# A change to a kernel

A Trainium2 kernel in raw Bass. Each change is traced through the code before it is run; then its result is given, and at the end why.

## The inputs

From the reference program:

~~~python
D_MODEL = 1024
BATCH = 1
SEQ = 4096
DEPTH = 1
DEC_BATCH = 1
DEC_SEQ = 32
PAST_LEN = 4096
CHUNK = 64
D_MIX = D_MODEL
D_A = D_MIX // 2
D_B = D_MIX - D_A
CONV_A = 3
CONV_B = 31
RMS_EPS = 1e-6
LN_EPS = 1e-5
D_IN = 4 * D_A + 3 * D_B
SPLITS = [D_A, 2 * D_A, 3 * D_A, 4 * D_A, 4 * D_A + D_B, 4 * D_A + 2 * D_B]
kernel_name = "hybrid_shortconv_conformerconv_stream_step"
_drawn_inputs = setup_inputs
def setup_inputs(seed: int = 0) -> dict:
    key = jax.random.key(seed)
    ks = jax.random.split(key, 14)
    f32 = jnp.float32
    return {
        "x_prompt": jax.random.normal(ks[0], (BATCH, SEQ, D_MODEL), f32),
        "x_sample": jax.random.normal(ks[1], (DEC_BATCH, DEC_SEQ, D_MODEL), f32),
        "state_conv_a": jax.random.normal(ks[2], (DEPTH, DEC_BATCH, CONV_A - 1, D_A), f32),
        "state_conv_b": 0.5 * jax.random.normal(ks[3], (DEPTH, DEC_BATCH, CONV_B - 1, D_B), f32),
        "norm_g": 1.0 + 0.02 * jax.random.normal(ks[4], (DEPTH, D_MODEL), f32),
        "w_in": jax.random.normal(ks[5], (DEPTH, D_MODEL, D_IN), f32) * D_MODEL ** -0.5,
        "conv_a_w": jax.random.normal(ks[6], (DEPTH, CONV_A, D_A), f32) * CONV_A ** -0.5,
        "conv_b_w": jax.random.normal(ks[7], (DEPTH, CONV_B, D_B), f32) * CONV_B ** -0.5,
        "conv_b_bias": 0.02 * jax.random.normal(ks[8], (DEPTH, D_B), f32),
        "ln_b_g": 1.0 + 0.02 * jax.random.normal(ks[9], (DEPTH, D_B), f32),
        "ln_b_b": 0.02 * jax.random.normal(ks[10], (DEPTH, D_B), f32),
        "w_out": jax.random.normal(ks[11], (DEPTH, D_MIX, D_MODEL), f32) * D_MIX ** -0.5,
        "final_norm_g": 1.0 + 0.02 * jax.random.normal(ks[12], (D_MODEL,), f32),
    }
def setup_inputs(seed=0):
    import zlib
    import numpy as np
    out = dict(_drawn_inputs(seed))
    spreads = {}
    factors = {'conv_b_bias': 6.37, 'ln_b_g': 8.0, 'ln_b_b': 8.0, 'final_norm_g': 2.888}
    for name, (base, spread) in spreads.items():
        noise = np.random.default_rng([zlib.crc32(name.encode()), seed]).standard_normal(out[name].shape)
        drawn = base * np.exp(spread * noise) if base else spread * noise
        out[name] = __import__('jax').numpy.asarray(drawn.astype(out[name].dtype))
    for name, factor in factors.items():
        out[name] = (out[name] * factor).astype(out[name].dtype)
    return out
~~~

## The kernel

This version passes the check below. Parts that the changes do not touch are left out, as marked.

~~~python
import concourse.bass as bass
from concourse import mybir
from contextlib import ExitStack
F32 = mybir.dt.float32
F32R = mybir.dt.float32r
I32 = mybir.dt.int32
ALU = mybir.AluOpType
ACT = mybir.ActivationFunctionType
P = 128
D = 1024
KC = D // P
DA = 512
JT = DA // P
SEQ, SAMPLE = 4096, 32
KA, KB = 3, 31
HA, HB = KA - 1, KB - 1
RMS_EPS, LN_EPS = 1e-6, 1e-5
RMS_SCALE = D ** -0.5
PASSES = 2
BLOCKS = 9
TB = 460
PAD = BLOCKS * TB - SEQ - SAMPLE
S0, P0 = PAD, PAD + SAMPLE
TOK = BLOCKS * TB
STAT_COLS = 4
STAT_ROWS = TB // STAT_COLS
VW = HB + SAMPLE + HB + (TB - P0)
VH = VW - TB - HB
UW = HA + TB
UH0 = UW - (HA + SAMPLE + HA + TB - P0)
ACCW = VW - HB
AC0 = ACCW - TB
TILES = [("g", 0), ("a", 0), ("g", 1), ("a", 1), ("zb", 0), ("zb", 1), ("h", 0), ("c", 0),
         ("b", 0), ("z", 0), ("h", 1), ("c", 1), ("b", 1), ("z", 1)]
SECTION = {"h": 0, "b": 1, "c": 2, "z": 3, "a": 4, "g": 5, "zb": 6}
M = len(TILES)
AT = {t: m for m, t in enumerate(TILES)}
ACT_TILES = [m for m, (k, _) in enumerate(TILES) if k in ("g", "zb", "h", "z")]
PROJ_BANKS = 7
STAT_BANK = 7
SLOT = 2 * D
LEAD = 3
EARLY = 8
def splits_at(p, i, m):
    if not isinstance(i, int):
        return None
    if p == 0 and i == 0:
        return (0, m + LEAD) if 0 <= m and m + LEAD < M else None
    if i == 0:
        return (p, EARLY + m) if 0 <= m and EARLY + m < M else None
    if i == BLOCKS - 1:
        return (p + 1, m - 2) if 2 <= m < 2 + EARLY else None
    return None
LN_AT = {"centre": 3, "square_sums": 5, "var_low": 6, "normalise": 7, "gate": 11, "b_low": 13}
TAPS = [(0, k) for k in range(13)]
_a, _b = [(1, k) for k in range(KB)], [(0, k) for k in range(13, KB)]
for _k in range(KB):
    TAPS.append(_a[_k])
    if _k < len(_b):
        TAPS.append(_b[_k])
NT = len(TAPS)
TAP_AT = {t: x for x, t in enumerate(TAPS)}
TAP_STOPS = {1: 13, 3: 22, 4: 29, 5: 36, 6: 43, 7: 45, 8: 48, 9: 50, 10: 54, 11: 57, 12: NT}
SQUARE_AT = {0: 0, 1: 1}
RSTD_AT = 7
SCALE_AT = [{8: 0, 9: 1}, {2: 0, 3: 1}]
HIGH_AT = [{10: 0, 11: 1}, {4: 0, 5: 1}]
LOW_AT = [{11: 0, 12: 1}, {5: 0, 6: 1}]
HALF = KC // 2
OB = 512
RT = OB // P
OBLOCKS = SEQ // OB
LN_OPS = 18
SAMPLE_ROWS = SEQ // P
RSQRT_SEED = 1597463007.0
def build_program(nc, A):
    ctx = ExitStack()
    with ctx:
        def sb(name, shape, dt=F32, scope=ctx):
            return scope.enter_context(nc.sbuf_tensor(name, shape, dt))
        def sb_two(name, shape, scope=ctx):
            with ExitStack() as short:
                split = sb(name, shape, F32R, short)
            return split, sb(f"{name}_f32", shape, F32, scope)
        def sem(name):
            return ctx.enter_context(nc.semaphore(name))
        conv_d = nc.dram_tensor("conv_spill", [DA, TOK], F32).ap()
        zb_d = nc.dram_tensor("zb_spill", [DA, TOK], F32).ap()
        outa_d = nc.dram_tensor("outa_spill", [DA, TOK], F32).ap()
        rstd_d = nc.dram_tensor("rstd_spill", [1, BLOCKS * P * STAT_COLS], F32).ap()
        W, W_f32 = sb_two("w_split", [P, 12 * SLOT])
        raw = sb("w_raw", [P, 2, D])
        ident = sb("ident", [P, P])
        mean_w, mean_w_f32 = sb_two("mean_w", [P, P])
        gain = sb("gain", [P, KC])
        wb = sb("conv_b_taps", [P, JT, KB])
        bias_b = sb("conv_b_bias_sb", [P, JT])
        wa = sb("conv_a_taps", [P, JT, KA])
        hist_b = sb("hist_b", [P, JT, HB])
        hist_a = sb("hist_a", [P, JT, HA])
        ln_g = sb("ln_g", [P, JT])
        ln_b = sb("ln_b", [P, JT])
        minus_half = sb("minus_half", [P, 1])
        eps = sb("rms_eps", [P, 1])
        ones = sb("ones", [P, 1])
        x_var = sb("x_mean_square_eps", [P, STAT_COLS])
        x_rs = sb("x_rstd_columns", [P, STAT_COLS])
        ssq = sb("row_mean_sq", [P, 2])
        mean_sq = sb("row_mean_sq_eps", [P, 2])
        rstd = sb("rstd", [P, 2])
        early = ExitStack()
        xT0, xT0_f32 = sb_two("xT0", [P, 2, KC, TB], early)
        spread = sb("rstd_spread", [P, TB], F32, early)
        sb("early_gap", [P, 4 * OB - TB], F32, early)
        W2 = sb("w_split_2", [P, 2 * SLOT], F32R, early)
        xT1, xT1_f32 = sb_two("xT1", [P, 2, KC, TB], early)
        xT, xT_f32 = [xT0, xT1], [xT0_f32, xT1_f32]
        v = sb("v", [P, 2, VW], F32, early)
        u = sb("u", [P, 2, UW], F32, early)
        tmp = sb("gates", [P, 2, TB], F32, early)
        acc = sb("conv_b_acc", [P, 2, ACCW], F32, early)
        szb = sb("szb", [P, TB], F32, early)
        ca = sb("conv_a_acc", [P, TB], F32, early)
        early.close()
# ... lines 125 to 131 left out
        def slot(m):
            t, n = (W, m) if m < 12 else (W2, m - 12)
            return t[:, n * SLOT:n * SLOT + D], t[:, n * SLOT + D:(n + 1) * SLOT]
        mix1, mix1_f32 = (t[:, 8 * SLOT:12 * SLOT].rearrange("p (l e t) -> p l e t", l=2, t=OB)
                          for t in (W, W_f32))
        MIX = [mix1, mix2[:, :, :, :]]
        MIX_F32 = [mix1_f32, mix2_f32[:, :, :, :]]
        ps = ctx.enter_context(nc.psum_tensor("ps", [P, 8, 512], F32))
        def x_stats(N):
            if isinstance(N, int) and N == 0:
                return ps[0:STAT_ROWS, 0:STAT_COLS, 0]
            return ps[0:STAT_ROWS, STAT_BANK, 0:STAT_COLS]
        def chunks_of(q, part, a, b):
            return xT_f32[q][:, part, a:b, :]
        def half_of(q, h, part):
            return chunks_of(q, part, HALF * h, HALF * (h + 1))
        QUARTERS = [(2 * r, 2 * r + 2) for r in range(4)]
        def out_pair(s):
            return ps[:, 2 * s:2 * s + 2, :].rearrange("p b t -> p (b t)")
        const_in = sem("const_in")
        ready0 = sem("pool_consts_ready")
# ... lines 153 to 179 left out
        gated = sem("gated_steps")
        conv_out = sem("conv_out")
        conv_out0 = sem("conv_out_sample")
        zb_out = sem("zb_out")
        outa_out = sem("outa_out")
# ... lines 185 to 209 left out
        def by_vector(c):
            return c < M * PASSES and c % 2 == 0
        def by_scalar(c):
            return LEAD <= c < M * PASSES and c % 2 == 0
        SCALED_BY_SCALAR = [c for c in range(M * PASSES) if by_scalar(c)]
        def weight_split(c):
            if by_vector(c):
                return w_lo_v, c // 2 + 1
            in_passes = M * PASSES
            return w_lo_p, c // 2 + 1 if c < in_passes else in_passes // 2 + c - in_passes + 1
        def need(eng, s, value):
            if not (isinstance(value, int) and value <= 0):
                eng.wait_ge(s, value)
        def v_count(p, i, j):
            return 20 * p + 2 * (j + 1) if first(i) else 20 * p + 3 + 2 * i + j
        STEP = {"u": (2, 1), "taps": (5, 4), "b": (7, 5), "out": (9, 6)}
        def gated_count(p, i, j, what, back=0):
            if first(i):
                return 114 * p + 9 * j + STEP[what][0] - back
            return 114 * p + 6 + 12 * i + 6 * j + STEP[what][1] - back
        def gated_count_before(p, i, j, what):
            if first(i):
                return gated_count(p - 1, BLOCKS - 1, j, what) if p else 0
            return 114 * p + 12 * i - 6 + 6 * j + STEP[what][1]
        def edge_count(p, i):
            return 21 * p + 5 if first(i) else 21 * p + 5 + 2 * i
        def first(i):
            return isinstance(i, int) and i == 0
        def run_blocks(eng, block, peeled=1):
            for p in range(PASSES):
                pairs = (BLOCKS - peeled) // 2 - 1
                for i in range(peeled):
                    block(p, i, i + BLOCKS * p, (BLOCKS * p + i) % 2)
                with eng.Fori(0, pairs) as it:
                    for o in range(2):
                        i = 2 * it + (peeled + o)
                        block(p, i, i + BLOCKS * p, (BLOCKS * p + peeled + o) % 2)
                for i in range(peeled + 2 * pairs, BLOCKS):
                    block(p, i, i + BLOCKS * p, (BLOCKS * p + i) % 2)
        def following(p, i):
            return (p + 1, 0) if isinstance(i, int) and i == BLOCKS - 1 else (p, i + 1)
        LAST = PASSES * BLOCKS - 1
        def last(n):
            return isinstance(n, int) and n == LAST
        def ln_cols(L):
            return S0 if is_last(L) else P0 + L * OB
        def ln_width(L):
            return P if is_last(L) else OB
        def run_steps(eng, step):
            for L in (0, 1):
                step(L, L % 2)
            with eng.Fori(0, (OBLOCKS - 4) // 2) as it:
                for o in range(2):
                    step(2 * it + (2 + o), o)
            for L in range(OBLOCKS - 2, OBLOCKS + 1):
                step(L, L % 2)
        def row_tiles(L):
            if is_last(L):
                return [(SAMPLE_ROWS, 0, SAMPLE)]
            return [(RT * L + r, r % 2, P) for r in range(RT)]
        def more(L, ahead):
            return not (isinstance(L, int) and L + ahead > OBLOCKS)
        def is_last(L):
            return isinstance(L, int) and L == OBLOCKS
        def ln_event(L, k):
            return LN_OPS * L + k
        block = ctx.enter_context(nc.Block())
        @block.sync
        def _(sp):
            chan = lambda t: t.rearrange("(j p) k -> p j k", p=P)
            consts = [(wb[:, :, :], chan(A["conv_b_w"])), (wa[:, :, :], chan(A["conv_a_w"])),
                      (hist_b[:, :, :], chan(A["state_conv_b"])), (hist_a[:, :, :], chan(A["state_conv_a"])),
                      (bias_b[:, :], A["conv_b_bias"]),
                      (ln_g[:, :], A["ln_b_g"]), (ln_b[:, :], A["ln_b_b"])]
            def load_x(i, q, h):
                src = A["xT"][i, :, h]
                sp.dma_start(half_of(q, h, 1), src.rearrange("p (k t) -> p k t", t=TB)).then_inc(x_in[h], 16)
            def send_rstd(i, N):
                sp.wait_ge(x_rstd, N + 1)
                dst = rstd_d[0, bass.ds(P * STAT_COLS * i, TB)].rearrange("(r c) -> r c", c=STAT_COLS)
                sp.dma_start(dst, x_rs[0:STAT_ROWS, :]).then_inc(x_rstd_out, 16)
            def spread_rstd(p, i, N):
                columns = bass.ds(P * STAT_COLS * i, TB)
                if p == 0:
                    sp.wait_ge(x_rstd_out, 16 * (N + 1))
                else:
                    sp.wait_ge(x_scaled, 2 * N)
                sp.dma_start(spread[:, :], rstd_d[:, columns].to_broadcast([P, TB])
                             ).then_inc(x_spread, 16)
            def load_w(p, m):
                c = M * p + m
                if c >= 2:
                    sp.wait_ge(*weight_split(c - 2))
                if p < PASSES:
                    k, j = TILES[m]
                    src = A["w_in"][SECTION[k] * JT + 2 * p + j]
                else:
                    src = A["w_out"][P * m:P * (m + 1), :]
                sp.dma_start(raw[:, c % 2, :], src).then_inc(w_in_s[c % 2], 16)
            def spill(dram, p, j, nj=1):
                return dram[P * (2 * p + j):P * (2 * p + j + nj), :].rearrange("(j p) t -> p j t", p=P)
            def store_conv(p, i, n):
                sp.wait_ge(taps_done, NT * n + NT)
                dst = spill(conv_d, p, 0, 2)
                if first(i):
                    sp.dma_start(dst[:, :, S0:P0], acc[:, :, 0:SAMPLE]).then_inc(conv_out0, 16)
                    sp.dma_start(dst[:, :, P0:TB], acc[:, :, AC0 + P0:]).then_inc(conv_out, 16)
                else:
                    sp.dma_start(dst[:, :, bass.ds(TB * i, TB)], acc[:, :, AC0:]).then_inc(conv_out, 16)
            def store_zb(p, i, n, j):
                sp.wait_ge(act_evac, 8 * n + 3 + j)
                sp.dma_start(spill(zb_d, p, j)[:, 0, bass.ds(TB * i, TB)], szb[:, :]).then_inc(zb_out, 16)
            def store_outa(p, i, n, j):
                sp.wait_ge(gated, gated_count(p, i, j, "out"))
                sp.dma_start(spill(outa_d, p, j)[:, 0, bass.ds(TB * i, TB)], tmp[:, 1, :]).then_inc(outa_out, 16)
            def store_states(p, i, kind):
                vs, us = (HB + SAMPLE - HB, UH0 + SAMPLE) if kind == "sample" else (VW - HB, UW - HA)
                sp.wait_ge(v_ready, v_count(p, i, 1))
                sp.dma_start(spill(A[f"new_b_{kind}"], p, 0, 2), v[:, :, vs:vs + HB]).then_inc(state_out, 16)
                sp.wait_ge(gated, gated_count(p, i, 1, "u"))
                sp.dma_start(spill(A[f"new_a_{kind}"], p, 0, 2), u[:, :, us:us + HA]).then_inc(state_out, 16)
            def load_cb(L, s):
                if not isinstance(L, int) or L >= 2:
                    sp.wait_ge(ln, ln_event(L - 2, LN_OPS))
                w = ln_width(L)
                src = conv_d.rearrange("(j p) t -> p j t", p=P)[:, :, bass.ds(ln_cols(L), w)]
                sp.dma_start(cb[s][:, :, 0:w], src).then_inc(cb_in[s], 16)
            def load_mix(L, s):
                if not isinstance(L, int) or L >= 2:
                    sp.wait_ge(out_done, RT * (L - 1))
                w = ln_width(L)
                for at, dram, arrived in ((0, outa_d, oa_in), (JT, zb_d, zt_in)):
                    if isinstance(L, int) and L == 0:
                        sp.wait_ge(projected, M * LAST + (9 if at == 0 else 10))
                    src = dram.rearrange("(j p) t -> p j t", p=P)[:, :, bass.ds(ln_cols(L), w)]
                    sp.dma_start(MIX_F32[s][:, 0, at:at + JT, 0:w], src).then_inc(arrived[s], 16)
            def proj_block(p, i, n, q):
                nxt = following(p, i)
                for m in range(-1, M):
                    w = splits_at(p, i, m + 1)
                    if w:
                        load_w(*w)
                    if m == -1 and not last(n):
                        need(sp, projected, M * n)
                        for h in range(2):
                            load_x(nxt[1], 1 - q, h)
                    if m == RSTD_AT and nxt[0] == 0:
                        send_rstd(nxt[1], n + 1)
                    if m == (-1 if nxt[0] else RSTD_AT + 1) and not last(n):
                        spread_rstd(*nxt, n + 1)
                    if m == 1 and not first(i):
                        store_conv(p, i - 1, n - 1)
                    if m == -1 and last(n):
                        sp.wait_ge(projected, M * LAST)
                        sp.wait_ge(conv_out, 16 * (LAST - 1))
                        sp.wait_ge(conv_out0, 16 * PASSES)
                        load_cb(0, 0)
                    if m == 3 and last(n):
                        load_cb(1, 1)
                        sp.dma_start(fgain[:, :], A["final_norm_g"].to_broadcast([P, D])).then_inc(fg_in, 16)
                    if m == AT["z", 0] and last(n):
                        sp.wait_ge(zb_out, 32 * (LAST + 1))
                        sp.wait_ge(outa_out, 32 * LAST)
# ... lines 373 to 375 left out
                    if m in (AT["z", 0], AT["z", 1]):
                        store_outa(p, i, n, int(m == AT["z", 1]))
                if first(i):
                    store_states(p, i, "sample")
                if isinstance(i, int) and i == BLOCKS - 1:
                    store_states(p, i, "prompt")
                    if not last(n):
                        store_conv(p, i, n)
            load_x(0, 0, 0)
# ... lines 385 to 387 left out
            load_w(0, 1)
            for dst, src in consts:
                sp.dma_start(dst, src).then_inc(const_in, 16)
            send_rstd(0, 0)
            load_w(0, 2)
            run_blocks(sp, proj_block, peeled=3)
            def rows_of(R, name):
                if isinstance(R, int) and R == SAMPLE_ROWS:
                    return A[f"{name}_sample"]
                return A[f"{name}_prompt"][bass.ds(P * R, P), :]
            def load_residual(R, s, rows):
                need(sp, h_done, R - 1)
                src = rows_of(R, "x")
                sp.dma_start(raw[0:rows, s, :], src).then_inc(res_in[s], 16)
            def store_y(R, s, rows):
                sp.wait_ge(y_done, R + 1)
                sp.dma_start(rows_of(R, "y"), hrow[0:rows, s, :]).then_inc(y_out[s], 16)
            def step(L, s):
                if isinstance(L, int) and L == 1:
                    store_conv(PASSES - 1, BLOCKS - 1, LAST)
                    sp.wait_ge(conv_out, 16 * (LAST + 1))
                if more(L, 2):
                    load_cb(L + 2, s)
                for r, (R, rs, rows) in enumerate(row_tiles(L)):
                    if not is_last(L):
                        sample = isinstance(R, int) and R + 1 == SAMPLE_ROWS
                        load_residual(R + 1, (rs + 1) % 2, SAMPLE if sample else P)
# ... lines 415 to 421 left out
            load_mix(1, 1)
            sp.wait_ge(conv_out, 16 * LAST)
            sp.wait_ge(state_out, 64 * PASSES)
            run_steps(sp, step)
# ... lines 426 to 428 left out
        def _(pool):
# ... lines 430 to 437 left out
            def row_rstd(r, rows, count):
                pool.wait_ge(h_sumsq, count)
                pool.tensor_tensor(mean_sq[0:rows, r:r + 1], ssq[0:rows, r:r + 1], eps[0:rows, :],
                                   ALU.add).then_inc(h_ms, 1)
                pool.wait_ge(h_ms, count)
                pool.tensor_tensor(rstd[0:rows, r:r + 1], mean_sq[0:rows, r:r + 1],
                                   minus_half[0:rows, :], ALU.pow).then_inc(h_rstd, 1)
            def x_sum_step(N, q, step):
                if step:
                    pool.wait_ge(x_sum, 4 * (N - 1) + step)
                else:
                    pool.wait_ge(x_sq, 2 * N + 2)
                to, of, k = [(0, 4, 2), (2, 6, 2), (0, 2, 2), (0, 1, 1)][step]
                sq = xT_f32[q][:, 0]
                pool.tensor_tensor(sq[:, to:to + k], sq[:, to:to + k], sq[:, of:of + k], ALU.add).then_inc(x_sum, 1)
            def x_row_rstd(N):
                pool.wait_ge(x_ms, N + 1)
                need(pool, x_rstd_out, 16 * N)
                pool.tensor_tensor(x_rs[0:STAT_ROWS, :], x_var[0:STAT_ROWS, :],
                                   minus_half[0:STAT_ROWS, :].to_broadcast([STAT_ROWS, STAT_COLS]),
                                   ALU.pow).then_inc(x_rstd, 1)
            def x_scale(N, q, a, b):
                pool.wait_ge(x_in[a // HALF], 16 * (N + 1))
                if isinstance(N, int) and N == 0:
                    pool.wait_ge(x_spread0, 2)
                else:
                    pool.wait_ge(x_spread, 16 * N)
                raw_x = chunks_of(q, 1, a, b)
                pool.tensor_tensor(raw_x, raw_x, spread[:, :].unsqueeze(1).to_broadcast([P, b - a, TB]),
                                   ALU.mult).then_inc(x_scaled, 1)
            def scale_w(p, m):
                c = M * p + m
                pool.wait_ge(w_in_s[c % 2], 16 * (c // 2 + 1))
                w = raw[:, c % 2, :].rearrange("p (k c) -> p k c", k=KC)
                pool.tensor_tensor(w, w, gain[:, :].unsqueeze(2).to_broadcast([P, KC, P]),
                                   ALU.mult).then_inc(w_scaled, 1)
            def weight_low(p, m):
                c = M * p + m
                pool.wait_ge(w_hi, c + 1)
                hi, lo = slot(m)
                pool.tensor_tensor(lo, raw[:, c % 2, :], hi.bitcast(F32), ALU.subtract).then_inc(w_lo_p, 1)
            def sums(L, s):
                w = ln_width(L)
                pool.wait_ge(cb_in[s], 8 * (L - s) + 16)
                if not isinstance(L, int) or L >= 1:
                    pool.wait_ge(ln, ln_event(L - 1, 16))
                pool.tensor_tensor(ta[:, :, 0:w], cb[s][:, 0:2, 0:w], cb[s][:, 2:4, 0:w],
                                   ALU.add).then_inc(ln_sum, 1)
                pool.wait_ge(ln_sum, 2 * L + 1)
                pool.tensor_tensor(ta[:, 0, 0:w], ta[:, 0, 0:w], ta[:, 1, 0:w], ALU.add).then_inc(ln_sum, 1)
            def sum_low(L):
                w = ln_width(L)
                pool.wait_ge(ln_sum_hi, L + 1)
                pool.tensor_tensor(ta_split[:, 0, 0:w], ta[:, 0, 0:w], ta_split[:, 1, 0:w].bitcast(F32),
                                   ALU.subtract).then_inc(ln_sum_lo, 1)
            def a_low(L, s):
                w = ln_width(L)
                pool.wait_ge(a_hi, L + 1)
                pool.tensor_tensor(MIX[s][:, 0, 0:JT, 0:w], MIX_F32[s][:, 0, 0:JT, 0:w],
                                   MIX[s][:, 1, 0:JT, 0:w].bitcast(F32), ALU.subtract).then_inc(a_lo, 1)
            def proj_block(p, i, n, q):
                for m in range(-1, M):
                    w = splits_at(p, i, m)
                    if w and not by_vector(M * w[0] + w[1]):
                        weight_low(*w)
                    w = splits_at(p, i, m + 1)
                    if w and w[0] < PASSES and not by_scalar(M * w[0] + w[1]):
                        scale_w(*w)
                    if not last(n):
                        if 1 <= m <= 4 and following(p, i)[0] == 0:
                            x_sum_step(n + 1, 1 - q, m - 1)
# ... lines 509 to 511 left out
                        if m in scale_at:
                            h = scale_at[m]
                            x_scale(n + 1, 1 - q, HALF * h, HALF * (h + 1))
                    if last(n) and m == 1:
                        sums(0, 0)
                        sum_low(0)
                    if last(n) and m == M - 4:
                        sums(1, 1)
                        sum_low(1)
                    if last(n) and m == M - 2:
                        a_low(0, 0)
            pool.wait_ge(gain_in, 16)
# ... lines 524 to 531 left out
            def step(L, s):
                for r, (R, rs, rows) in enumerate(row_tiles(L)):
                    row_rstd(rs, rows, R + 1)
                    if r == 0 and more(L, 1):
                        a_low(L + 1, 1 - s)
                    if r == 1 and more(L, 2):
                        sums(L + 2, s)
                        sum_low(L + 2)
            run_steps(pool, step)
        @block.scalar
        def _(act):
            def square(N, q, h):
                act.wait_ge(x_in[h], 16 * (N + 1))
                act.activation(half_of(q, h, 0), half_of(q, h, 1), ACT.Square,
                               scale=RMS_SCALE).then_inc(x_sq, 1)
            def x_mean_square(N):
                act.wait_ge(x_stat, N + 1)
                act.activation(x_var[0:STAT_ROWS, :], x_stats(N), ACT.Identity,
                               bias=eps[0:STAT_ROWS, :]).then_inc(x_ms, 1)
            def high(N, q, h):
                act.wait_ge(x_scaled, 2 * N + h + 1)
                act.activation(xT[q][:, 0, HALF * h:HALF * (h + 1), :], half_of(q, h, 1), ACT.Copy).then_inc(x_hi, 1)
            def high_first(r):
                act.wait_ge(*[(x_scaled0, 1), (x_scaled0, 2), (x_scaled, 1), (x_scaled, 2)][r])
                a, b = QUARTERS[r]
                act.activation(xT[0][:, 0, a:b, :], chunks_of(0, 1, a, b), ACT.Copy).then_inc(x_hi, 1)
# ... lines 558 to 572 left out
            def evacuate(p, i, n, q, m):
                kind, j = TILES[m]
                e = ACT_TILES.index(m)
                act.wait_ge(projected, M * n + m + 1)
                bank = ps[:, m % PROJ_BANKS, 0:TB]
                if kind == "g":
                    if j == 0:
                        need(act, gated, gated_count_before(p, i, 1, "u"))
                    else:
                        need(act, outa_out, 32 * n)
                    act.activation(tmp[:, j, :], bank, ACT.Sigmoid).then_inc(act_evac, 1)
                elif kind == "zb":
                    need(act, zb_out, 32 * n + 16 * j)
                    act.activation(szb[:, :], bank, ACT.Silu).then_inc(act_evac, 1)
                elif kind == "h":
# ... lines 588 to 598 left out
            def mixed_a_high(L, s):
                w = ln_width(L)
                act.wait_ge(oa_in[s], 8 * (L - s) + 16)
                if isinstance(L, int) and L == 0:
                    act.wait_ge(projected, M * LAST + 11)
                act.activation(MIX[s][:, 1, 0:JT, 0:w], MIX_F32[s][:, 0, 0:JT, 0:w],
                               ACT.Copy).then_inc(a_hi, 1)
            def squares(L, s):
                w = ln_width(L)
                act.wait_ge(ln, ln_event(L, 1))
                act.activation(tb[:, :, 0:w], cb[s][:, 0:2, 0:w], ACT.Square).then_inc(ln_sq, 1)
                act.wait_ge(ln_mean, L + 1)
                act.activation(ta[:, :, 0:w], cb[s][:, 2:4, 0:w], ACT.Square).then_inc(ln_sq, 1)
            def sum_high(L):
                w = ln_width(L)
                act.wait_ge(ln_sum, 2 * L + 2)
                act.activation(ta_split[:, 1, 0:w], ta[:, 0, 0:w], ACT.Copy).then_inc(ln_sum_hi, 1)
            def var_high(L):
                w = ln_width(L)
                act.wait_ge(ln, ln_event(L, 3))
                act.activation(tb_split[:, 1, 0:w], tb[:, 0, 0:w], ACT.Copy).then_inc(ln_var_hi, 1)
            def silus(L, s):
                w = ln_width(L)
                act.wait_ge(ln, ln_event(L, 16))
                for j in range(JT):
                    act.activation(cb[s][:, j, 0:w], cb[s][:, j, 0:w], ACT.Silu, scale=ln_g[:, j:j + 1],
                                   bias=ln_b[:, j:j + 1]).then_inc(ln_silu, 1)
            def mixed_b_high(L, s):
                w = ln_width(L)
                act.wait_ge(ln, ln_event(L, 17))
                if isinstance(L, int) and L == 0:
                    act.wait_ge(projected, M * LAST + 12)
                act.activation(MIX[s][:, 1, JT:, 0:w], cb[s][:, :, 0:w], ACT.Copy).then_inc(b_hi, 1)
            first_ln = {LN_AT["centre"]: [squares], LN_AT["normalise"] + 2: [silus],
                        M - 3: [mixed_a_high], M - 2: [mixed_b_high]}
            def proj_block(p, i, n, q):
                for m in range(-1, M):
                    w = splits_at(p, i, m)
                    if w:
                        weight_high(*w)
                    if m in ACT_TILES:
                        evacuate(p, i, n, q, m)
                    if last(n):
                        for what in first_ln.get(m, []):
                            what(0, 0)
                        if m in (1, M - 4):
                            sum_high(int(m > 1))
                        if m == LN_AT["square_sums"]:
                            var_high(0)
                        continue
                    nxt = following(p, i)
                    if m in SQUARE_AT and nxt[0] == 0:
                        square(n + 1, 1 - q, SQUARE_AT[m])
                    if m == RSTD_AT and nxt[0] == 0:
                        x_mean_square(n + 1)
                    if m in HIGH_AT[nxt[0]]:
                        high(n + 1, 1 - q, HIGH_AT[nxt[0]][m])
            square(0, 0, 0)
            square(0, 0, 1)
            act.wait_ge(ready0, 5)
            x_mean_square(0)
            weight_high(0, 0)
            act.wait_ge(x_spread0, 1)
            act.activation(spread[:, :], ps[:, STAT_BANK, 0:TB], ACT.Copy).then_inc(x_spread0, 1)
            weight_high(0, 1)
            for r in range(4):
                high_first(r)
            weight_high(0, 2)
            run_blocks(act, proj_block)
            def row_square(R, s, rows):
                act.wait_ge(h_done, R + 1)
                act.activation(out_pair(2)[0:rows, :], hrow[0:rows, s, :], ACT.Square, scale=RMS_SCALE,
                               accum_out=ssq[0:rows, s:s + 1]).then_inc(h_sumsq, 1)
            def step(L, s):
                for r, tile in enumerate(row_tiles(L)):
                    if r == 0 and more(L, 1):
                        squares(L + 1, 1 - s)
                        var_high(L + 1)
                    row_square(*tile)
                    if more(L, 1) and r < 3:
                        (mixed_a_high, silus, mixed_b_high)[r](L + 1, 1 - s)
                    if more(L, 2) and r == 1:
                        sum_high(L + 2)
            run_steps(act, step)
        @block.vector
        def _(dve):
            def low(N, q, h):
                dve.wait_ge(x_hi, 2 * N + h + 3)
                take_low(q, HALF * h, HALF * (h + 1))
            def take_low(q, a, b):
                dve.tensor_tensor(xT[q][:, 1, a:b, :], chunks_of(q, 1, a, b),
                                  xT[q][:, 0, a:b, :].bitcast(F32), ALU.subtract).then_inc(x_lo, 1)
            def weight_low(p, m):
                c = M * p + m
                dve.wait_ge(w_hi, c + 1)
                hi, lo = slot(m)
                dve.tensor_tensor(lo, raw[:, c % 2, :], hi.bitcast(F32), ALU.subtract).then_inc(w_lo_v, 1)
            def window_edges(p, i, n):
                need(dve, taps_done, NT * n)
                if first(i):
                    js = slice(2 * p, 2 * p + 2)
                    need(dve, state_out, 64 * p)
                    dve.tensor_copy(v[:, :, 0:HB], hist_b[:, js, :]).then_inc(edges, 1)
                    dve.memset(v[:, :, HB + SAMPLE:2 * HB + SAMPLE], 0.0).then_inc(edges, 1)
                    dve.tensor_copy(u[:, :, UH0:UH0 + HA], hist_a[:, js, :]).then_inc(edges, 1)
                    dve.memset(u[:, :, UH0 + HA + SAMPLE:P0 + HA], 0.0).then_inc(edges, 1)
                    dve.memset(u[:, :, 0:UH0], 0.0).then_inc(edges, 1)
                else:
                    dve.wait_ge(state_out, 64 * p + 32)
                    dve.tensor_copy(v[:, :, VH:VH + HB], v[:, :, VW - HB:VW]).then_inc(edges, 1)
                    dve.tensor_copy(u[:, :, 0:HA], u[:, :, UW - HA:UW]).then_inc(edges, 1)
            def make_v(p, i, n, q, j):
                if j == 0:
                    dve.wait_ge(edges, edge_count(p, i))
                dve.wait_ge(act_evac, 8 * n + 1 + j)
                dve.wait_ge(projected, M * n + AT["a", j] + 1)
                bank = AT["a", j] % PROJ_BANKS
                parts = [(HB, S0, SAMPLE), (VH + HB + P0, P0, TB - P0)] if first(i) else [(VH + HB, 0, TB)]
                for at, c, w in parts:
                    dve.tensor_tensor(v[:, j, at:at + w], ps[:, bank, c:c + w], tmp[:, j, c:c + w],
                                      ALU.mult).then_inc(v_ready, 1)
            def tap(p, i, n, x):
                j, k = TAPS[x]
                a, w = (0, ACCW) if first(i) else (AC0, TB)
                window, dst = v[:, j, a + k:a + k + w], acc[:, j, a:a + w]
                jj = 2 * p + j
                if k == 0:
                    if j == 0:
                        need(dve, conv_out, 16 * n)
                        if not first(i) or p:
                            dve.wait_ge(conv_out0, 16 * (p + (not first(i))))
                    dve.wait_ge(v_ready, v_count(p, i, j))
                    dve.tensor_scalar(dst, window, wb[:, jj, 0:1], bias_b[:, jj:jj + 1], ALU.mult,
                                      ALU.add).then_inc(taps_done, 1)
                else:
                    dve.wait_ge(taps_done, NT * n + TAP_AT[j, k - 1] + 1)
                    dve.scalar_tensor_tensor(dst, window, wb[:, jj, k:k + 1], dst, ALU.mult,
                                             ALU.add).then_inc(taps_done, 1)
            def conv_a(p, i, n, q, j):
                dve.wait_ge(act_evac, 8 * n + (5 if j == 0 else 7))
                dve.wait_ge(projected, M * n + AT["c", j] + 1)
                bank = AT["c", j] % PROJ_BANKS
                parts = [(UH0 + HA, S0, SAMPLE), (HA + P0, P0, TB - P0)] if first(i) else [(HA, 0, TB)]
                need(dve, gated, gated_count(p, i, j, "u", back=len(parts)))
                for at, c, w in parts:
                    dve.tensor_tensor(u[:, j, at:at + w], ps[:, bank, c:c + w], tmp[:, 0, c:c + w],
                                      ALU.mult).then_inc(gated, 1)
                jj = 2 * p + j
                for k in range(KA):
                    dve.wait_ge(gated, gated_count(p, i, j, "taps", back=KA - k))
                    if k == 0:
                        dve.tensor_scalar(ca[:, :], u[:, j, 0:TB], wa[:, jj, 0:1], None,
                                          ALU.mult).then_inc(gated, 1)
                    else:
                        dve.scalar_tensor_tensor(ca[:, :], u[:, j, k:k + TB], wa[:, jj, k:k + 1],
                                                 ca[:, :], ALU.mult, ALU.add).then_inc(gated, 1)
            def halves(i):
                return [(UH0, S0, SAMPLE), (P0, P0, TB - P0)] if first(i) else [(0, 0, TB)]
            def gate_b(p, i, n, q, j):
                dve.wait_ge(projected, M * n + AT["b", j] + 1)
                dve.wait_ge(gated, gated_count(p, i, j, "taps"))
                bank = AT["b", j] % PROJ_BANKS
                for a, c, w in halves(i):
                    dve.tensor_tensor(ca[:, a:a + w], ps[:, bank, c:c + w], ca[:, a:a + w],
                                      ALU.mult).then_inc(gated, 1)
            def gate_z(p, i, n, q, j):
                dve.wait_ge(act_evac, 8 * n + (6 if j == 0 else 8))
                dve.wait_ge(gated, gated_count(p, i, j, "b"))
                for a, c, w in halves(i):
                    dve.tensor_tensor(tmp[:, 1, c:c + w], ca[:, a:a + w], tmp[:, 1, c:c + w],
                                      ALU.mult).then_inc(gated, 1)
            serve = {AT["a", 0]: (make_v, 0), AT["a", 1]: (make_v, 1), AT["c", 0]: (conv_a, 0),
                     AT["b", 0]: (gate_b, 0), AT["z", 0]: (gate_z, 0), AT["c", 1]: (conv_a, 1),
                     AT["b", 1]: (gate_b, 1), AT["z", 1]: (gate_z, 1)}
            tap_stops_last = {1: 8, 3: 13, 4: 19, 5: 25, 6: 31, 7: 35, 8: 40, 9: 42, 10: 46}
            def chained(L, k, instruction):
                need(dve, ln, ln_event(L, k - 1))
                instruction().then_inc(ln, 1)
            def centre(L, s):
                w = ln_width(L)
                dve.wait_ge(ln_mean, L + 1)
                mean = ps[:, STAT_BANK, 0:w].unsqueeze(1).to_broadcast([P, JT, w])
                chained(L, 1, lambda: dve.tensor_tensor(cb[s][:, :, 0:w], cb[s][:, :, 0:w], mean, ALU.subtract))
            def square_sums(L, s):
                w = ln_width(L)
                dve.wait_ge(ln_sq, 2 * L + 2)
                chained(L, 2, lambda: dve.tensor_tensor(tb[:, :, 0:w], tb[:, :, 0:w], ta[:, :, 0:w], ALU.add))
                chained(L, 3, lambda: dve.tensor_tensor(tb[:, 0, 0:w], tb[:, 0, 0:w], tb[:, 1, 0:w], ALU.add))
            def var_low(L, s):
                w = ln_width(L)
                dve.wait_ge(ln_var_hi, L + 1)
                chained(L, 4, lambda: dve.tensor_tensor(tb_split[:, 0, 0:w], tb[:, 0, 0:w],
                                                        tb_split[:, 1, 0:w].bitcast(F32), ALU.subtract))
            def normalise(L, s):
                w = ln_width(L)
                var, y, t = ps[:, STAT_BANK, 0:w], ta[:, 0, 0:w], ta[:, 1, 0:w]
                dve.wait_ge(ln_var, L + 1)
                chained(L, 5, lambda: dve.tensor_scalar(y, var, LN_EPS, None, ALU.add))
                chained(L, 6, lambda: dve.tensor_scalar(y.bitcast(I32), y.bitcast(I32), -0.5, RSQRT_SEED,
                                                        ALU.mult, ALU.add))
                for k in range(3):
                    chained(L, 7 + 3 * k, lambda: dve.scalar_tensor_tensor(t, y, -0.5, y, ALU.mult, ALU.mult))
                    chained(L, 8 + 3 * k, lambda: dve.scalar_tensor_tensor(t, var, LN_EPS, t, ALU.add, ALU.mult))
                    chained(L, 9 + 3 * k, lambda: dve.scalar_tensor_tensor(y, t, 1.5, y, ALU.add, ALU.mult))
                yb = y.unsqueeze(1).to_broadcast([P, JT, w])
                chained(L, 16, lambda: dve.tensor_tensor(cb[s][:, :, 0:w], cb[s][:, :, 0:w], yb, ALU.mult))
            def gate(L, s):
                w = ln_width(L)
                dve.wait_ge(zt_in[s], 8 * (L - s) + 16)
                dve.wait_ge(ln_silu, 4 * L + 4)
                chained(L, 17, lambda: dve.tensor_tensor(cb[s][:, :, 0:w], cb[s][:, :, 0:w],
                                                         MIX_F32[s][:, 0, JT:, 0:w], ALU.mult))
            def b_low(L, s):
                w = ln_width(L)
                dve.wait_ge(b_hi, L + 1)
                chained(L, 18, lambda: dve.tensor_tensor(MIX[s][:, 0, JT:, 0:w], cb[s][:, :, 0:w],
                                                         MIX[s][:, 1, JT:, 0:w].bitcast(F32), ALU.subtract))
            first_ln = {LN_AT["centre"]: [centre], LN_AT["square_sums"]: [square_sums],
                        LN_AT["var_low"]: [var_low], LN_AT["normalise"]: [normalise], LN_AT["gate"]: [gate],
                        LN_AT["b_low"]: [b_low]}
            taps_left = []
            def take_taps(L, count):
                if isinstance(L, int) and L == 0:
                    for x in taps_left[:count]:
                        tap(PASSES - 1, BLOCKS - 1, LAST, x)
                    del taps_left[:count]
            def proj_block(p, i, n, q):
                done = 0
                stops = tap_stops_last if last(n) else TAP_STOPS
                window_edges(p, i, n)
                for m in range(M):
                    w = splits_at(p, i, m)
                    if w and by_vector(M * w[0] + w[1]):
                        weight_low(*w)
                    if not last(n) and m in LOW_AT[following(p, i)[0]]:
                        low(n + 1, 1 - q, LOW_AT[following(p, i)[0]][m])
                    if last(n):
                        for what in first_ln.get(m, []):
                            what(0, 0)
# ... lines 838 to 841 left out
                    done = max(done, stops.get(m, done))
                if not last(n):
                    for x in range(done, NT):
                        tap(p, i, n, x)
# ... lines 846 to 854 left out
            dve.wait_ge(x_spread0, 2)
            for a, b in QUARTERS[0:2]:
                part = chunks_of(0, 1, a, b)
                dve.tensor_tensor(part, part, spread[:, :].unsqueeze(1).to_broadcast([P, 2, TB]),
                                  ALU.mult).then_inc(x_scaled0, 1)
            for r, (a, b) in enumerate(QUARTERS):
                dve.wait_ge(x_hi, r + 1)
                take_low(0, a, b)
            weight_low(0, 2)
            dve.wait_ge(ready0, 6)
            dve.tensor_copy(mean_w[:, :], mean_w_f32[:, :]).then_inc(mean_w_ready, 1)
            dve.wait_ge(const_in, 112)
            run_blocks(dve, proj_block)
            def add_residual(R, s, rows):
                dve.wait_ge(out_done, R + 1)
                dve.wait_ge(res_in[s], 8 * (R - s) + 16)
                need(dve, y_out[s], 8 * (R - s))
                dve.tensor_tensor(hrow[0:rows, s, :], out_pair(s)[0:rows, :], raw[0:rows, s, :],
                                  ALU.add).then_inc(h_done, 1)
            def finish_rows(R, s, rows):
                dve.wait_ge(h_rstd, R + 1)
                dve.scalar_tensor_tensor(hrow[0:rows, s, :], hrow[0:rows, s, :], rstd[0:rows, s:s + 1],
                                         fgain[0:rows, :], ALU.mult, ALU.mult).then_inc(y_done, 1)
            def step(L, s):
                tiles = row_tiles(L)
                n1, o = not is_last(L), 1 - s
                if n1:
                    centre(L + 1, o)
                take_taps(L, 3)
                if not (isinstance(L, int) and L == 0):
                    finish_rows(RT * L - 1, (RT - 1) % 2, P)
                if n1:
                    square_sums(L + 1, o)
                take_taps(L, 1)
                if n1:
                    var_low(L + 1, o)
                add_residual(*tiles[0])
                if n1:
                    normalise(L + 1, o)
                    finish_rows(*tiles[0])
                take_taps(L, 4)
                if len(tiles) > 1:
                    add_residual(*tiles[1])
                if n1:
                    gate(L + 1, o)
                if len(tiles) > 1:
                    finish_rows(*tiles[1])
                take_taps(L, 4)
                if len(tiles) > 1:
                    add_residual(*tiles[2])
                if n1:
                    b_low(L + 1, o)
                if len(tiles) > 1:
                    finish_rows(*tiles[2])
                take_taps(L, NT)
                if len(tiles) > 1:
                    add_residual(*tiles[3])
                if not n1:
                    finish_rows(*tiles[0])
            dve.wait_ge(fg_in, 16)
            run_steps(dve, step)
        @block.tensor
        def _(pe):
            def split_product(out, terms, start=True, stop=True):
                mm = None
                for x, (ahi, alo, bhi, blo) in enumerate(terms):
                    pe.matmul(out, ahi, bhi, start=(start and x == 0), stop=False)
                    pe.matmul(out, ahi, blo, start=False, stop=False)
                    mm = pe.matmul(out, alo, bhi, start=False, stop=(stop and x == len(terms) - 1))
                return mm
            def x_statistics(N, q):
                if isinstance(N, int) and N == 0:
                    terms = [(0, x_sum0, 2), (HALF, x_sum0, 4)]
                else:
                    terms = [(0, x_sum, 4 * N)]
                sq = xT_f32[q][:, 0].rearrange("p k (r c) -> p k c r", c=STAT_COLS)
                for k, s, count in terms:
                    pe.wait_ge(s, count)
                    for c in range(STAT_COLS):
                        mm = pe.matmul(x_stats(N)[:, c:c + 1], sq[:, k, c, :], ones[:, :],
                                       start=(k == 0), stop=(k == terms[-1][0]))
                mm.then_inc(x_stat, 1)
            def project(p, i, n, q, m):
                if first(i):
                    pe.wait_ge(*weight_split(M * p + m))
                b = (m - PROJ_BANKS) % M
                kind, j = TILES[b]
                if m < PROJ_BANKS:
                    if b in ACT_TILES:
                        need(pe, act_evac, 8 * (n - 1) + ACT_TILES.index(b) + 1)
                    else:
                        need(pe, gated, gated_count_before(p, i, j, "u" if kind == "c" else "b"))
                elif b in ACT_TILES:
                    pe.wait_ge(act_evac, 8 * n + ACT_TILES.index(b) + 1)
                elif kind == "a":
                    pe.wait_ge(v_ready, v_count(p, i, j))
                else:
                    pe.wait_ge(gated, gated_count(p, i, j, "u" if kind == "c" else "b"))
                hi, lo = slot(m)
                x = xT[q]
                begins = isinstance(n, int) and n == 0
                parts = QUARTERS if begins else [(0, HALF), (HALF, KC)]
                for h, (a, b) in enumerate(parts):
                    if m == 0:
                        pe.wait_ge(x_lo, h + 1 if begins else 2 * n + h + 3)
                    mm = split_product(ps[:, m % PROJ_BANKS, 0:TB],
                                       [(hi[:, P * k:P * (k + 1)], lo[:, P * k:P * (k + 1)],
                                         x[:, 0, k, :], x[:, 1, k, :])
                                        for k in range(a, b)], a == 0, b == KC)
                mm.then_inc(projected, 1)
            def channel_mean(L, split, done):
                w, dst = ln_width(L), ps[:, STAT_BANK, :]
                pe.matmul(dst[:, 0:w], mean_w[:, :], split[:, 1, 0:w], start=True, stop=False)
                pe.matmul(dst[:, 0:w], mean_w[:, :], split[:, 0, 0:w], start=False, stop=True).then_inc(done, 1)
            def mean(L):
                pe.wait_ge(ln_sum_lo, L + 1)
                channel_mean(L, ta_split, ln_mean)
            def var(L):
                pe.wait_ge(ln, ln_event(L, 4))
                channel_mean(L, tb_split, ln_var)
            def proj_block(p, i, n, q):
                for m in range(M):
                    if m == RSTD_AT and not last(n) and following(p, i)[0] == 0:
                        x_statistics(n + 1, 1 - q)
                    if last(n) and m == LN_AT["centre"]:
                        pe.wait_ge(mean_w_ready, 1)
                        mean(0)
                    if last(n) and m == LN_AT["normalise"]:
                        var(0)
                    project(p, i, n, q, m)
            pe.wait_ge(ready0, 6)
            x_statistics(0, 0)
            pe.wait_ge(x_rstd, 1)
            to = ps[:, STAT_BANK, 0:TB].rearrange("p (r c) -> p c r", c=STAT_COLS)
            for c in range(STAT_COLS):
                mm = pe.matmul(to[:, c, :], x_rs[0:STAT_ROWS, c:c + 1].to_broadcast([STAT_ROWS, P]),
                               ident[0:STAT_ROWS, 0:STAT_ROWS], start=True, stop=True)
            mm.then_inc(x_spread0, 1)
            run_blocks(pe, proj_block)
            def rows_out(L, s, r, R, rs):
                pe.wait_ge(a_lo, L + 1)
                pe.wait_ge(ln, ln_event(L, LN_OPS))
                need(pe, h_done, R - 1)
                mx = MIX[s]
                for half_d in range(2):
                    cols = slice(512 * half_d, 512 * half_d + 512)
                    terms = []
                    for e in range(KC):
                        hi, lo = slot(e)
                        terms.append((mx[:, 1, e, P * r:P * (r + 1)], mx[:, 0, e, P * r:P * (r + 1)],
                                      hi[:, cols], lo[:, cols]))
                    mm = split_product(ps[:, 2 * rs + half_d, :], terms)
                mm.then_inc(out_done, 1)
            def step(L, s):
                n1 = not is_last(L)
                if n1:
                    mean(L + 1)
                for r, (R, rs, _) in enumerate(row_tiles(L)):
                    rows_out(L, s, r, R, rs)
                    if n1 and r == 0:
                        var(L + 1)
            pe.wait_ge(act_evac, 8 * LAST + ACT_TILES.index(AT["h", 1]) + 1)
            pe.wait_ge(gated, gated_count(1, BLOCKS - 1, 0, "b"))
            pe.wait_ge(*weight_split(M * PASSES + KC - 1))
            run_steps(pe, step)
def kernel(**inputs):
    import numpy as _np
    import concourse.bacc as _bacc
    from concourse import mybir as _mybir
    from concourse.bass_utils import run_bass_kernel_spmd as _run
    c = _np.ascontiguousarray
# ... lines 1026 to 1054 left out
    for name, a in arrays.items():
        feed[f"in_{name}"] = a
        A[name] = nc.dram_tensor(f"in_{name}", a.shape, _mybir.dt.from_np(a.dtype), kind="ExternalInput").ap()
    for name, shape in outs.items():
        A[name] = nc.dram_tensor(f"out_{name}", shape, F32, kind="ExternalOutput").ap()
# ... lines 1060 to 1065 left out
~~~

## The check

Each version is built for the chip and then run in the instruction-level simulator with its race detector on. The run must end, and the outputs must be finite and agree with the reference within bounds. A version can fail by a data race, a semaphore race, a deadlock, NaN or inf, wrong values, a read of memory that it has not written, or a refusal by the build. The simulator fills memory that was never written with NaN and refuses most reads of bytes that still belong to an earlier tile.

## Change 1, to the kernel above

~~~diff
--- before.py
+++ after.py
@@ -36,7 +36,8 @@
 M = len(TILES)
 AT = {t: m for m, t in enumerate(TILES)}
 ACT_TILES = [m for m, (k, _) in enumerate(TILES) if k in ("g", "zb", "h", "z")]
-PROJ_BANKS = 7
+PROJ_BANKS = 5
+ACC_BANK = 5
 STAT_BANK = 7
 SLOT = 2 * D
 LEAD = 3
@@ -720,19 +721,21 @@
             def tap(p, i, n, x):
                 j, k = TAPS[x]
                 a, w = (0, ACCW) if first(i) else (AC0, TB)
-                window, dst = v[:, j, a + k:a + k + w], acc[:, j, a:a + w]
+                window, held = v[:, j, a + k:a + k + w], acc[:, j, a:a + w]
+                part = held if last(n) else ps[:, ACC_BANK + j, a:a + w]
                 jj = 2 * p + j
+                if k == (0 if last(n) else KB - 1):
+                    need(dve, conv_out, 16 * n)
+                    if not first(i) or p:
+                        dve.wait_ge(conv_out0, 16 * (p + (not first(i))))
                 if k == 0:
-                    if j == 0:
-                        need(dve, conv_out, 16 * n)
-                        if not first(i) or p:
-                            dve.wait_ge(conv_out0, 16 * (p + (not first(i))))
                     dve.wait_ge(v_ready, v_count(p, i, j))
-                    dve.tensor_scalar(dst, window, wb[:, jj, 0:1], bias_b[:, jj:jj + 1], ALU.mult,
+                    dve.tensor_scalar(part, window, wb[:, jj, 0:1], bias_b[:, jj:jj + 1], ALU.mult,
                                       ALU.add).then_inc(taps_done, 1)
                 else:
+                    dst = held if k == KB - 1 else part
                     dve.wait_ge(taps_done, NT * n + TAP_AT[j, k - 1] + 1)
-                    dve.scalar_tensor_tensor(dst, window, wb[:, jj, k:k + 1], dst, ALU.mult,
+                    dve.scalar_tensor_tensor(dst, window, wb[:, jj, k:k + 1], part, ALU.mult,
                                              ALU.add).then_inc(taps_done, 1)
             def conv_a(p, i, n, q, j):
                 dve.wait_ge(act_evac, 8 * n + (5 if j == 0 else 7))
~~~

### Trace

1. Hunks in order.
- Hunk 1: `PROJ_BANKS` goes 7 → 5 and `ACC_BANK = 5` is new. This touches `m % PROJ_BANKS` in `evacuate`, `make_v`, `conv_a`, `gate_b` and `project`, and `b = (m - PROJ_BANKS) % M` in `project`.
- Hunk 2: `tap` keeps partial sums in `ps[:, ACC_BANK + j, a:a + w]` (banks 5 and 6), except in the last block. The tap k = 30 writes `acc`. The waits on `conv_out` and `conv_out0` move from k = 0, j = 0 to k = 30 of both j.

2. Does the accumulator fit its bank? PAD = 9·460 − 4096 − 32 = 12 and P0 = 44. VW = 30 + 32 + 30 + 416 = 508, ACCW = 478, AC0 = 18. Columns 0:478 in the first block and 18:478 otherwise lie inside 512 fp32. It fits.

3. Are the operands legal? `scalar_tensor_tensor(dst, window, wb, part, ...)` has one SBUF tensor, one PSUM tensor and an SBUF scalar. The Trainium skill's PSUM page allows VectorE one PSUM tensor input and 4-byte writes. All of this is fp32 with matching partitions, so it is legal.

4. Is each partial written before it is read? k = 0 writes `part` over the same a:a+w. Each later k waits `NT * n + TAP_AT[j, k - 1] + 1`, the completion of its predecessor. The next block's k = 0 on j comes after the loop has issued all NT taps, and `window_edges` waits `need(dve, taps_done, NT * n)`. No stale read.

5. Is `acc` protected from the store that is still reading it? Only k = 30 now writes it in non-last blocks, and it waits `conv_out, 16 * n` first, plus `conv_out0`. The last block uses k = 0, j = 0 in TAPS order as first writer with the same wait. `store_conv` waits `NT * n + NT`. Block n's k = 30 needs the store of block n−1, issued by sync at m = 1 of block n, which needs only the previous taps. No cycle appears there.

6. Does anything else use banks 5 and 6? Projections now use 0–4 and statistics use bank 7. `x_stats(0)` uses column 0 of banks 0–3. `out_pair(2)` is banks 4 and 5, written by `row_square` only in the final steps after `h_done`. That increment comes from DVE work issued behind the previous blocks' taps, whose completion the last block's `window_edges` waited for, and the last block's taps stay in SBUF. Clean.

7. Now bank reuse within a block. Tile m uses bank m % 5, and its predecessor in that bank is m − 5. m = 5: b = 0, g0, `act_evac` 8n + 1. m = 6: b = 1, a0, `v_ready`. m = 12: b = 7, c0, `gated` "u". m = 13: b = 8, b0, `gated` "b". Each waits for the right tile's reader.

8. Bank reuse across blocks. With seven banks, 14 % 7 = 0, so (m − 7) % 14 shares m's bank. With five, 14 % 5 = 4. By hand for the next block:
- m = 0 writes bank 0. Last user: tile 10 (h1). `b` = 9 (z0, bank 4).
- m = 1 writes bank 1. Last user: tile 11 (c1). `b` = 10.
- m = 2 writes bank 2. Last user: tile 12 (b1). `b` = 11 (c1).
- m = 3 writes bank 3. Last user: tile 13 (z1). `b` = 12 (b1).
- m = 4 writes bank 4. Last user: tile 9. `b` = 13, which is later, hence sufficient.
So four waits name the tile just before the one whose reader must finish.

9. Could other waits close it? Take pass 0, block 0 → 1. m = 0 waits `x_lo`, fed by `low` at DVE m = 11 and 12. The first half's `low` waits for ScalarE's `high` at m = 10, issued behind `evacuate` of tile 10 on a FIFO engine, so bank 0 is covered here. The second half's `low`, at m = 12, stands ahead of tile 12's service in the printed part of the loop and behind tile 11's, so bank 1 looks covered too.

10. m = 2, bank 2, block 1: its wait is `gated_count_before(p, i, j, "u")` with j = 1. For p = 0, i = 1 that is 0 + 12 − 6 + 6 + 1 = 13. In block 0 `gated_count(0, 0, 1, "b")` is 9 + 7 = 16, and "u" is 9 + 2 = 11, "taps" 14. The value 13 falls before `gate_b(1)`, whose two PSUM reads `ps[:, bank, c:c + w]` with bank = 12 % 5 = 2 produce counts 15 and 16. m = 0 waits for `act_evac` 6 and m = 1 for 7, neither of which follows `gate_b(1)`. `x_lo` was issued before it. PE issue order brings no reader's completion. Nothing orders the matmul into bank 2 after DVE's read.

11. A middle trip, pass 0, i = 5: `gated_count_before` gives 60 − 6 + 6 + 1 = 61, while block 4's "b" on j = 1 is 6 + 48 + 6 + 5 = 65. The read again lies beyond the wait.

12. Pass 1 is worse. `LOW_AT[1]` is {5: 0, 6: 1}, so `x_lo` is complete by DVE's m = 6. m = 0 then waits `act_evac` 8(n−1) + 6, while tile 10's evacuation is increment 7 on that scale. ScalarE's read of bank 0 is unordered against the matmul with `start=True`. The last transition, n = 16 → 17, has the same values: 134 awaited, 135 needed. Most lines of `evacuate` for h and z are left out, but its bank expression and wait are printed.

13. Bank 3 at m = 3 has `gated` "b" of j = 1 as its wait. Tile 13 is evacuated by ScalarE under `act_evac` 8n, which that count does not imply. That is a further exposed bank, subject to the left-out z lines.

14. Weighing: bounds, operands, `acc` reuse and the moved waits hold. The cross-block bank arithmetic does not. The earliest fault is PE's write of bank 2 in block 1 against VectorE's `gate_b` read, present at every block transition, with bank 0 joining in pass 1. The Trainium skill's PSUM page says two engines on one bank and quadrant collide, so the bank must be guarded by semaphore. Values may survive when the timing is kind, but the missing order should be reported first, as a data race on PSUM.

Verdict before the run: it fails with a data race (chance of passing: 4 in 100).

### Result

The version failed with a data race.

~~~text
PsumBankConflict: PSUM bank conflict (core 0): PE WRITE(ps) and the earlier DVE READ(ps) both use PSUM bank 2, partitions 0-31, and nothing orders them: the earlier instruction is DVE instruction #102 and engine PE is only synchronized with DVE instructions through #100.
Prior Instruction I-2495 : DVE TensorTensor out=[dt.float32@conv_a_acc_set+44:[[460, 128], [1, 416]]] in=[dt.float32@ps_set+1068:[[4096, 128], [1, 416]], dt.float32@conv_a_acc_set+44:[[460, 128], [1, 416]]] op=AluOpType.mult  update:S[gated_steps]++1
Current Instruction I-5960 :  PE Matmult wait:S[gated_steps]>=R[PE_tmp_5957] out=[dt.float32@ps_set+1024:[[4096, 128], [1, 460]]] in=[dt.float32r@xT1_set:[[7360, 128], [1, 460]], dt.float32r@w_split_set+4096:[[24576, 128], [1, 128]]] start_tensor_calc=True stop_tensor_calc=False tile_size=(128, 128) tile_position=(0, 0) 
~~~

## Trying a fix

Step 10 found it: DVE #102 is `gate_b`'s second half (`ps` 1068 = 1024 + P0, 416 columns); the PE write uses slot 2 (4096 = 2·SLOT) and `xT1`, hence block 1. The same slip sits before `run_steps(pe, step)`, whose waits still name seven-bank readers.

~~~diff
--- before.py
+++ after.py
@@ -941,5 +941,5 @@
                 if first(i):
                     pe.wait_ge(*weight_split(M * p + m))
-                b = (m - PROJ_BANKS) % M
+                b = m - PROJ_BANKS if m >= PROJ_BANKS else M - 1 - (M - 1 - m) % PROJ_BANKS
                 kind, j = TILES[b]
                 if m < PROJ_BANKS:
@@ -1017,6 +1017,6 @@
                     if n1 and r == 0:
                         var(L + 1)
-            pe.wait_ge(act_evac, 8 * LAST + ACT_TILES.index(AT["h", 1]) + 1)
-            pe.wait_ge(gated, gated_count(1, BLOCKS - 1, 0, "b"))
+            pe.wait_ge(act_evac, 8 * LAST + ACT_TILES.index(AT["z", 1]) + 1)
+            pe.wait_ge(gated, gated_count(1, BLOCKS - 1, 1, "b"))
             pe.wait_ge(*weight_split(M * PASSES + KC - 1))
             run_steps(pe, step)
~~~

Tiles 0 to 4 now wait for readers of tiles 10, 11, 12, 13 and 9, the true last users. For block 1 the count for tile 2 becomes 17, one beyond the needed 16; `gate_z` supplies it without the next block's matmuls. The tail waits cover h1, c1, b1 and z1 in banks 0 to 3. The remaining risk is a left-out wait or aliasing around `acc`; the later waits show no cycle. Chance of passing: 88 in 100.

The patched version passed the check.

The run confirms the mended `b`; the patched version was not run on a chip. It cures the fault. The tail hunk, tested alone by no run, adds order not needed: `rows_out` already waits `ln` 18, likely behind `gate_b` (the lines that call it are left out), and `var(1)`, before bank 3, follows z1's evacuation. With it, `mean(1)` and the first `rows_out` also wait for z1's evacuation.

## Why change 1 failed

`b = (m - PROJ_BANKS) % M` names a bank's previous user across blocks only if the bank count divides M = 14. Seven did: tiles m and m + 7 shared a bank, which protected these lines before.

A run on a chip can go wrong: the Trainium skill's PSUM page says a TensorE write and a VectorE read at once in one bank and quadrant raise `PSUM_COLLISION` and can return wrong data. Whether they overlap in time on a chip was not tested.

The trace in hindsight. The verdict before the run was right, and steps 8 and 10 decided it.

Step 5 is too broad in one detail: it puts the store of block n−1 at m = 1 of block n. For the first block of pass 1, sync issues that store at the end of the block before. Its conclusion that no cycle appears is not changed by this.

Step 13 is too broad: "which that count does not imply". For block 1 of a pass the count lies 17 past the pass's start, at the first `gate_z` increment of block 0 for j = 1. That `gate_z` waits for z1's evacuation, so z1 is covered there. At the other transitions the count is b1's own, and the gap stands.

Step 14 lists only bank 0 as joining in pass 1, which is too narrow. Bank 1 joins as well: with `x_lo` complete by DVE's m = 6, m = 1 waits only for `act_evac` of tile 10, while bank 1 was last read by `conv_a` for c1, tile 11.

The gaps in banks 0, 1 and 3 were not reported by the run of the failing version, which stopped first. The patched version waits on tiles 10, 11 and 13 there, so it has none of them.

The trace left out `rows_out`, which writes banks 0 to 3 after the last block. The failing version's explicit waits before `run_steps(pe, step)` do not name the last readers of banks 1 to 3, but other waits likely order them. Steps 9 and 13 lean partly on left-out lines, as they say.

To carry over. When a change alters how many PSUM banks a rotation uses, recompute for each early tile of the next block which tile last used its bank, and compare that with the tile its wait names. A wait on a reader ordered after that tile's reader also serves, as for tile 4 here. A modulo over the tile count names the last user of every bank only while the bank count divides the tile count.
